# A change to a kernel

A Trainium2 kernel in Tile. Each change is traced through the code before it is run; then its result is given, and at the end why.

## The inputs

From the reference program:

~~~python
D_MODEL = 1024
BATCH = 1
SEQ = 128
DEPTH = 1
DEC_BATCH = 1
DEC_SEQ = 1024
PAST_LEN = 128
GRID_W = 64
GLA_HEADS = 4
GLA_DK = D_MODEL // 16
GLA_DV = D_MODEL // 8
GLA_LOWRANK = 16
GLA_GATE_NORM = 16.0
HGRN_HEADS = 4
HGRN_EXPAND = D_MODEL // 8
HGRN_DV = D_MODEL // 8
GLA_KW = GLA_HEADS * GLA_DK
GLA_VW = GLA_HEADS * GLA_DV
HGRN_KW = HGRN_HEADS * HGRN_EXPAND
HGRN_VW = HGRN_HEADS * HGRN_DV
IN_SIZES = (GLA_KW, GLA_KW, GLA_VW, GLA_VW, 2 * GLA_LOWRANK, HGRN_KW, 2 * HGRN_KW, HGRN_VW, HGRN_VW)
IN_WIDTH = GLA_KW * 2 + GLA_VW * 2 + 2 * GLA_LOWRANK + HGRN_KW * 3 + HGRN_VW * 2
FFN_HIDDEN = ((8 * D_MODEL // 3 + 127) // 128) * 128
CONV_W = 3
CHUNK = 16
EPS = 1e-6
kernel_name = 'hybrid_gla_hgrn2_diffusion_step'
_drawn_inputs = setup_inputs
def setup_inputs(seed: int = 0) -> dict:
    key = jax.random.key(seed)
    ks = jax.random.split(key, 24)
    n = lambda i, shape: jax.random.normal(ks[i], shape, jnp.float32)
    return {
        'x_prompt': n(0, (BATCH, SEQ, D_MODEL)),
        'x_sample': n(1, (DEC_BATCH, DEC_SEQ, D_MODEL)),
        'state_gla': 0.5 * n(2, (DEC_BATCH, DEPTH, 2, GLA_HEADS, GLA_DK, GLA_DV)),
        'state_hgrn': 0.5 * n(3, (DEC_BATCH, DEPTH, 2, HGRN_HEADS, HGRN_EXPAND, HGRN_DV)),
        'c': n(4, (DEC_BATCH, D_MODEL)),
        'c_ctx': n(5, (D_MODEL,)),
        'w_ada': 0.5 * D_MODEL ** -0.5 * n(6, (DEPTH, D_MODEL, 6 * D_MODEL)),
        'b_ada': 0.02 * n(7, (DEPTH, 6 * D_MODEL)),
        'norm1': 1.0 + 0.02 * n(8, (DEPTH, D_MODEL)),
        'norm2': 1.0 + 0.02 * n(9, (DEPTH, D_MODEL)),
        'w_in': D_MODEL ** -0.5 * n(10, (DEPTH, D_MODEL, IN_WIDTH)),
        'w_gla_up': GLA_LOWRANK ** -0.5 * n(11, (DEPTH, 2, GLA_LOWRANK, GLA_KW)),
        'b_gla': 0.1 * n(12, (DEPTH, 2, GLA_KW)),
        'hgrn_lb': 0.5 * n(13, (DEPTH + 1, 2, HGRN_KW)),
        'gla_norm': 1.0 + 0.02 * n(14, (DEPTH, GLA_DV)),
        'hgrn_norm': 1.0 + 0.02 * n(15, (DEPTH, HGRN_DV)),
        'w_out': D_MODEL ** -0.5 * n(16, (DEPTH, D_MODEL, D_MODEL)),
        'w_ffn_up': D_MODEL ** -0.5 * n(17, (DEPTH, D_MODEL, 2 * FFN_HIDDEN)),
        'ffn_conv': (CONV_W * CONV_W) ** -0.5 * n(18, (DEPTH, CONV_W, CONV_W, 2 * FFN_HIDDEN)),
        'b_ffn_conv': 0.02 * n(19, (DEPTH, 2 * FFN_HIDDEN)),
        'w_ffn_down': FFN_HIDDEN ** -0.5 * n(20, (DEPTH, FFN_HIDDEN, D_MODEL)),
        'final_norm': 1.0 + 0.02 * n(21, (D_MODEL,)),
    }
def setup_inputs(seed=0):
    import zlib
    import numpy as np
    out = dict(_drawn_inputs(seed))
    spreads = {}
    factors = {'state_gla': 8.0,
     'state_hgrn': 7.513,
     'norm2': 8.0,
     'gla_norm': 8.0,
     'hgrn_norm': 8.0,
     'b_ffn_conv': 8.0,
     'final_norm': 2.749}
    for name, (base, spread) in spreads.items():
        noise = np.random.default_rng([zlib.crc32(name.encode()), seed]).standard_normal(out[name].shape)
        drawn = base * np.exp(spread * noise) if base else spread * noise
        out[name] = __import__('jax').numpy.asarray(drawn.astype(out[name].dtype))
    for name, factor in factors.items():
        out[name] = (out[name] * factor).astype(out[name].dtype)
    return out
~~~

## The kernel

This version passes the check below. Parts that the changes do not touch are left out, as marked.

~~~python
from contextlib import ExitStack, nullcontext
from itertools import chain
import concourse.bass as bass
import concourse.tile as tile
from concourse import mybir
from concourse._compat import with_exitstack
F32 = mybir.dt.float32
F32R = mybir.dt.float32r
BF16 = mybir.dt.bfloat16
U8 = mybir.dt.uint8
AF = mybir.ActivationFunctionType
ALU = mybir.AluOpType
PSUM = bass.MemoryType.PSUM
DRAM = bass.MemoryType.DRAM
P = 128
D = 1024
NS = 1024
NT = 1152
NTILE = 9
KT = 8
BL = 384
# ... lines 22 to 40 left out
def kernel_body(ctx: ExitStack, tc: tile.TileContext, ins, outs, stop=None):
    nc = tc.nc
    y_prompt, y_sample, new_gla, new_hgrn = outs
    def pool(stack, name, bufs, space=None, side=None):
        kw = {} if space is None else {"space": space}
        if side is not None:
            kw["side"] = side
        return stack.enter_context(tc.tile_pool(name=name, bufs=bufs, reuse_waits="tile", **kw))
    mm = nc.tensor.matmul
# ... lines 50 to 52 left out
    def split_lo(eng, out, full, hi):
        return eng.tensor_tensor(out, full, hi.bitcast(F32), op=ALU.subtract)
# ... lines 55 to 67 left out
    scr_merged = [[dram.tile([P, 2, 2, BL], F32, name=f"scr_m{p}_{b}") for b in range(3)] for p in range(4)]
# ... lines 69 to 79 left out
    slots = {"w": [wpa], "raw": [rawp], "n": 0, "fixed": None, "raws": [], "hold": False, "held": []}
# ... lines 81 to 83 left out
    def next_raw():
        slots["raws"].append(slots["raws"].pop(0))
        return slots["raws"][-1]
    def load_w(srcs, shape, eng):
        if slots["fixed"]:
            raw = next_raw()
            hi, lo = slots["fixed"].pop(0)
            slots["fixed"].append((hi, lo))
        else:
            wp = turn("w")
            raw = turn("raw").tile([P] + shape, F32, name="raw", tag="raw")
            hi = wp["h"].tile([P] + shape, F32R, name="wh", tag="wh")
            lo = wp["l"].tile([P] + shape, F32R, name="wl", tag="wl")
        if isinstance(srcs, (list, tuple)):
            n = shape[-1] // len(srcs)
            for i, src in enumerate(srcs):
# ... lines 100 to 102 left out
        def split():
            nc.scalar.activation(hi, raw, AF.Copy)
            split_lo(eng, lo, raw, hi)
        if slots["hold"]:
            slots["held"].append(split)
        else:
            split()
        return hi, lo
    def split_w_out(f):
        for i, t in enumerate(load_w(w_out[f * P : (f + 1) * P, :], [D], nc.gpsimd)):
            nc.gpsimd.dma_start(scr_wo[f][:, i, :], t.bitcast(F32))
    def reload_w_out(f):
        slots["n"] += 1
        wp = turn("w")
        hi = wp["h"].tile([P, D], F32R, name="wh", tag="wh")
        lo = wp["l"].tile([P, D], F32R, name="wl", tag="wl")
        for i, t in enumerate((hi, lo)):
            nc.sync.dma_start(t.bitcast(F32), scr_wo[f][:, i, :])
        return hi, lo
    def w_cols(wap, c, eng):
        return load_w(wap[:, c : c + P].rearrange("(k p) c -> p k c", p=P), [KT, P], eng)
    def w_rows(wap, r, eng):
        return load_w(wap[r * P : (r + 1) * P, :], [D], eng)
    def w_wide(wap, cs, eng):
        n = 2 * P // len(cs)
        return [
            load_w(
                [wap[i * 512 : (i + 1) * 512, c : c + n].rearrange("(k p) c -> p k c", p=P) for c in cs],
                [4, 2 * P],
                eng,
            )
            for i in range(2)
        ]
    w_in = ins["w_in"][0]
    w_out = ins["w_out"][0]
    w_up = ins["w_ffn_up"][0]
# ... lines 139 to 146 stand in the diff
    def seq_w_out(*fs):
        for f in fs:
            stored.add(len(seq))
# ... lines 150 to 156 stand in the diff
            seq_cols(1024 + (2 * tau + i) * P)
        for c in (2080, 2592, 1568):
            seq_cols(c + tau * P)
        if tau == 0:
            seq_wide(3104)
        seq_w_out(2 * tau, 2 * tau + 1)
    seq_cols(3616)
    for c in (2080, 2592, 1568):
        seq_cols(c + 2 * P)
    seq_wide(3104 + 2 * P)
    seq_w_out(4, 5)
    seq_cols(3616 + P)
    for c in (2080, 2592, 1568):
        seq_cols(c + 3 * P)
    seq_w_out(6, 7)
    seq_cols(3616 + 2 * P)
    def held_cols():
        slots["hold"] = True
        w = w_cols(w_in, 3616 + 3 * P, nc.gpsimd)
        slots["hold"] = False
        return w
    seq.append((1, held_cols))
    n_in = len(seq)
    for f in (0, 1, 2, 7):
        seq.append((1, lambda f=f: reload_w_out(f)))
    seq.append((1, lambda: reload_w_out(0)))
    n_out = len(seq)
    lo_t, hi_t, lo_f, hi_f = slice(0, 512), slice(512, NS), slice(0, 512), slice(512, D)
    def row(c, fs):
        return w_down[c * P : (c + 1) * P, fs]
    PRODUCTS = {
        1: lambda j: (scr_g[2 * j][:, lo_t], row(2 * j, lo_f)),
        2: lambda j: (scr_g[2 * j + 1][:, lo_t], row(2 * j + 1, lo_f)),
# ... lines 190 to 198 left out
    def seq_product(p):
        for j in range(NPAIR):
            seq.append((1, lambda j=j: load_pair(p, j)))
    for p in (1, 2, 6):
        seq_product(p)
    seq.append((0, lambda: split_prompt()))
    for f in range(NHID):
        seq.append((1, lambda f=f: w_rows(w_down, f, nc.vector)))
    for p in (7, 5, 4, 3):
        seq_product(p)
    pos = {"used": 0, "issued": 0, "got": [], "end": n_in + 3, "slots": 3}
    def prefetch_w(limit=99):
        slots = 0
        k = pos["used"]
        while k < pos["end"] and slots + seq[k][0] <= min(limit, pos["slots"]):
            slots += seq[k][0]
            if k >= pos["issued"]:
                pos["got"].append(seq[k][1]())
                pos["issued"] = k + 1
            k += 1
    def next_w():
        prefetch_w()
        while pos["used"] in stored:
            pos["used"] += 1
            prefetch_w()
        pos["used"] += 1
        return pos["got"][pos["used"] - 1]
    def next_ws(n):
        prefetch_w()
        pos["used"] += n
        return pos["got"][pos["used"] - n : pos["used"]]
    es_ps1 = ExitStack()
    ps_mm = pool(es_ps1, "ps_mm", 2, PSUM)
    ps_lv = pool(es_ps1, "ps_lv", 2, PSUM)
    ps_x = pool(es_ps1, "ps_x", 1, PSUM)
    ps_o = pool(es_ps1, "ps_o", 2, PSUM)
    ps_a = pool(es_ps1, "ps_a", 1, PSUM)
    es_h = ExitStack()
    hp = pool(es_h, "h1", 48, side="right")
    es1 = ExitStack()
    pjp = pool(es1, "pj", 13)
    es0 = ExitStack()
    rowp = pool(es0, "rows", 1)
    wap_ = pool(es0, "wa", 12)
    xp = pool(es0, "x", 3)
    tp = pool(es0, "t", 7)
    crow = rowp.tile([16, P], F32, name="crow")
    nc.sync.dma_start(crow[0:8, :], ins["c_ctx"].rearrange("(k p) -> k p", p=P))
    nc.sync.dma_start(crow[8:16, :], ins["c"].rearrange("o (k p) -> (o k) p", p=P))
    nc.sync.dma_start(ident, ins["ident"])
    modr = {}
    def load_bias(gi, g):
        nc.vector.memset(modr[g], 0.0)
        t = modr[g][:, :]
        pitch = list(t.ap[0])[0]
        for v in range(2):
            dst = bass.AP(t.tensor, t.offset + v * pitch, [[32 * pitch, 4], [1, 512]])
            nc.scalar.dma_start(dst, ins["b_ada"][0, gi * 2048 : (gi + 1) * 2048].rearrange("(j n) -> j n", j=4))
    csil = rowp.tile([16, P], F32, name="csil")
    nc.scalar.activation(csil, crow, AF.Sigmoid)
    nc.vector.tensor_tensor(csil, csil, crow, op=ALU.mult)
    cT = mixc.tile([P, KT, 32], F32, name="cT")
    nc.vector.memset(cT, 0.0)
    pt = ps_x.tile([P, 512], F32, name="x", tag="x")
    nc.tensor.transpose(pt[:, 0:16], csil, ident[0:16, 0:16])
    nc.vector.tensor_copy(cT[:, :, 0:2], pt[:, 0:16].rearrange("p (v k) -> p k v", v=2))
    def ada_cols(g, js, dst):
        pt = ps_x.tile([P, 4, P], F32, name="x", tag="x")
        for q in range(4):
            nc.tensor.transpose(pt[:, q, :], modr[g][:, q * P : (q + 1) * P], ident)
        for jj, j in enumerate(js):
            nc.vector.tensor_copy(dst[:, 4 * jj : 4 * jj + 4, :], pt[:, :, 32 * j : 32 * j + 2])
    vrow = rowp.tile([P, P], F32, name="vrow")
    nc.vector.memset(vrow, 0.0)
    r = 0
    col = {}
    for nm, ap, n in (
        ("norm1", ins["norm1"].rearrange("o (k p) -> (o k) p", p=P), 8),
        ("norm2", ins["norm2"].rearrange("o (k p) -> (o k) p", p=P), 8),
        ("b_gla", ins["b_gla"].rearrange("o d (k p) -> (o d k) p", p=P), 4),
        ("lb", ins["hgrn_lb"].rearrange("l d (k p) -> (l d k) p", p=P), 16),
        ("gla_norm", ins["gla_norm"], 1),
        ("hgrn_norm", ins["hgrn_norm"], 1),
        ("conv_b", ins["b_ffn_conv"].rearrange("o (k p) -> (o k) p", p=P), 44),
    ):
        nc.scalar.dma_start(vrow[r : r + n, :], ap)
        col[nm] = r
        r += n
    vcol = const.tile([P, P], F32, name="vcol")
    x_in = {}
    begun = {}
    def chain_on(key, fn):
        with tc.issue_after(begun[key].ins) if key in begun else nullcontext():
            begun[key] = fn()
        return begun[key]
    def load_x(t):
        x_in[t] = (xp if t > 5 else wap_).tile([P, D], F32, name="xt", tag="xt" if t > 5 else "wa")
        chain_on("sp", lambda: nc.sync.dma_start(x_in[t], x_src(t)))
    def load_weight(n):
        def fn():
            prefetch_w(n)
            return anchor["load"]
        chain_on("sp", fn)
    def pmm(*args, **kw):
        return chain_on("pe", lambda: mm(*args, skip_group_check=True, **kw))
    def pturn(out, in_, by):
        return chain_on("pe", lambda: nc.tensor.transpose(out, in_, by))
    def rstd_of(sq_pool, x, tag, junk=None):
        if junk is None:
            junk = sq_pool.tile([P, D], BF16, name="junk", tag="junk" + tag, bufs=1)
        st = sq_pool.tile([P, 2], F32, name="st", tag="st" + tag, bufs=4)
        nc.scalar.activation(junk, x, AF.Square, accum_out=st[:, 0:1])
        nc.vector.tensor_scalar(st[:, 0:1], st[:, 0:1], 1.0 / D, EPS, op0=ALU.mult, op1=ALU.add)
        anchor["pow"] = nc.gpsimd.tensor_tensor(st[:, 1:2], st[:, 0:1], mhalf[:, 0:1], op=ALU.pow)
        return st
# ... lines 314 to 321 stand in the diff
        t = modA[i][:, :]
# ... lines 323 to 329 stand in the diff
    for j in range(2):
        nc.vector.tensor_tensor(
            sel[:, 2 * j : 2 * j + 2], ident[:, 32 * j : 32 * j + 2], ident[:, 64 + 32 * j : 66 + 32 * j], op=ALU.add
        )
    pt = ps_x.tile([P, 512], F32, name="x", tag="x")
    pturn(pt[:, 0:P], vrow, ident)
    nc.vector.tensor_copy(vcol, pt[:, 0:P])
    pieces_of = {}
    def load_piece(i, kt):
        wa = pieces_of[i, kt] = wap_.tile([P, 2, 512], F32, name="wa", tag="wa")
# ... lines 340 to 357 stand in the diff
        nc.vector.tensor_copy(b1[i], pt[:, :, 0:2])
        for v in range(2):
            nc.vector.scalar_tensor_tensor(
                s1[i][:, :, v],
                pt[:, :, 2 + v],
                one_c[:, 0:1],
                vcol[:, col["norm1"] + 4 * i : col["norm1"] + 4 * i + 4],
                op0=ALU.add,
                op1=ALU.mult,
            )
    lbt = mixc.tile([P, 4, 8], F32, name="lbt")
    l0 = vcol[:, col["lb"] : col["lb"] + 8]
    l1 = vcol[:, col["lb"] + 8 : col["lb"] + 16]
    nc.vector.tensor_tensor(lbt[:, 0, :], l0, l1, op=ALU.max)
    nc.vector.tensor_tensor(lbt[:, 1, :], l0, lbt[:, 0, :], op=ALU.subtract)
    nc.vector.tensor_tensor(lbt[:, 2, :], l1, lbt[:, 0, :], op=ALU.subtract)
    nc.scalar.activation(lbt[:, 1:3, :], lbt[:, 1:3, :], AF.Exp)
    nc.vector.tensor_tensor(lbt[:, 3, :], lbt[:, 1, :], lbt[:, 2, :], op=ALU.add)
    nc.vector.reciprocal(lbt[:, 3, :], lbt[:, 3, :])
    lb_c = mixc.tile([P, 8], F32, name="lb_c")
    om_c = mixc.tile([P, 8], F32, name="om_c")
    nc.vector.tensor_tensor(lb_c, lbt[:, 1, :], lbt[:, 3, :], op=ALU.mult)
    nc.vector.tensor_tensor(om_c, lbt[:, 2, :], lbt[:, 3, :], op=ALU.mult)
    h1h = [[hp.tile([P, BL], F32R, name=f"h1h{k}", tag="h") for _ in range(3)] for k in range(KT)]
    h1l = [[hp.tile([P, BL], F32R, name=f"h1l{k}", tag="h") for _ in range(3)] for k in range(KT)]
    def new_pj(nm):
        return pjp.tile([P, BL], F32, name=nm, tag="pj")
    def evac(ps, nm, scale=1.0):
        t = new_pj(nm)
        nc.scalar.activation(t, ps, AF.Copy, scale=scale)
        return t
    first_q, first_k = {}, {}
    wlr = rowp.tile([P, KT, 32], F32, name="wlr")
    turned_x, kept_t, lr_sum = {}, {}, {}
    def turn_x(g, kt):
        pool_, tag = ((ps_o, "o"), (ps_lv, "lv"))[kt % 2]
        pt = turned_x[g, kt] = pool_.tile([P, BL], F32, name="x", tag=tag)
        for i in range(3):
            pturn(pt[:, i * P : (i + 1) * P], x_in[3 * g + i][:, kt * P : (kt + 1) * P], ident)
    kept_x = {}
    def keep_x(g, kt, act=False):
# ... lines 399 to 406 stand in the diff
        if act:
            nc.scalar.activation(dst, turned_x[g, kt], AF.Copy)
        else:
            nc.vector.tensor_copy(dst, turned_x[g, kt])
        turned_x[g, kt] = dst
    def modulate(g, kt, act, lo_eng):
        src = turned_x[g, kt]
        t = kept_t[g, kt] = tp.tile([P, BL], F32, name="tt", tag="tt")
        for c0, c1, v in [(0, BL, 1)] if g < 2 else [(0, 2 * P, 1), (2 * P, BL, 0)]:
            s_, b_ = s1[kt // 4][:, kt % 4, v : v + 1], b1[kt // 4][:, kt % 4, v : v + 1]
            if act:
                nc.scalar.activation(t[:, c0:c1], src[:, c0:c1], AF.Identity, scale=s_, bias=b_)
            else:
                nc.vector.tensor_scalar(t[:, c0:c1], src[:, c0:c1], s_, b_, op0=ALU.mult, op1=ALU.add)
# ... lines 421 to 538 stand in the diff
    mraw = wap_.tile([P, 7, P], F32, name="mraw", tag="wa")
    chain_on("sp", lambda: nc.sync.dma_start(mraw, ins["masks"]))
    with tc.issue_after(begun["lo"].ins):
        nc.vector.tensor_copy(masks, mraw)
        for j in range(0, P, LB):
            nc.vector.tensor_copy(low_masks[j : j + LB], mraw[j : j + LB, 0:NLOW, j : j + LB])
    es0.close()
    s2 = const.tile([P, KT, 2], F32, name="s2")
    b2 = const.tile([P, KT, 2], F32, name="b2")
    gate1, conv_c, last_head, w_late, again = {}, [], [], {}, {}
    vp = pool(es1, "v", 4)
    fbp = pool(es1, "fb", 2)
    kp = pool(es1, "k", 2)
    ktp = pool(es1, "kt", 2)
    mp = pool(es1, "m15", 3)
    stp = pool(es1, "stt", 23)
    qp = pool(es1, "q", 5)
    sp = pool(es1, "s", 8)
    op_ = pool(es1, "on", 3)
    sm = pool(es1, "small", 4)
    BN = [slice(b * BL, (b + 1) * BL) for b in range(3)]
    ORDER = (2, 1, 0)
    T_ORDER = (6, 7, 8, 3, 4, 5, 0, 1, 2)
    def proj_d_steps(w, b, done):
        hi, lo = w
        ps = ps_mm.tile([P, BL], F32, name="mm", tag="mm")
        n = 0
        for kt in range(KT):
            for a, h in ((hi, h1h), (hi, h1l), (lo, h1h)):
                anchor["fill"] = mm(ps, a[:, kt, :], h[kt][b], start=(n == 0), stop=(n == 23))
                n += 1
            if kt == KT - 1:
                done(ps)
            yield 3 * BL
    def proj_t_steps(w, t, done):
        ps = ps_mm.tile([P, 2 * P], F32, name="mm", tag="mm")
        ts_ = slice(t % 3 * P, (t % 3 + 1) * P)
        n = 0
        for kt in range(KT):
            hi, lo = w[kt // 4]
            for h, a in ((h1h, hi), (h1h, lo), (h1l, hi)):
                anchor["fill"] = mm(
# ... lines 581 to 583 left out
            if kt == KT - 1:
                done(ps)
            yield 3 * 2 * P
    def cols_steps(into, nm, scale=1.0):
        w = next_w()
        for b in ORDER:
            def done(ps, b=b):
                into[b] = evac(ps, nm, scale)
            yield from proj_d_steps(w, b, done)
    def v_steps(into):
        w = next_w()
        vs = [vp.tile([P, NTILE, P], F32, name="v", tag="v") for _ in range(2)]
        into.extend(vs)
# ... lines 597 to 601 left out
    def g_steps(into, norm_col):
        w = next_w()
        for b in range(3):
            def done(ps, b=b):
# ... lines 606 to 611 left out
                into[b] = g
            yield from proj_d_steps(w, b, done)
    D_COLS, V_COLS = 9 * KT * BL, 3 * NTILE * KT * 2 * P
# ... lines 615 to 617 left out
    for n in range(6):
# ... lines 619 to 621 left out
        u.tau = n
        u.heads = [(0, 64), (64, P)] if u.gla else [(0, P)]
        u.q, u.k, u.f, u.bb = {}, {}, {}, {}
        u.v, u.g = [], [{} for _ in u.heads]
        u.tot, u.res, u.stf, u.stb = {}, {}, {}, {}
        groups.append(u)
# ... lines 628 to 631 left out
    def fill_steps():
        early = []
        for f in range(2):
            early.append(qp.tile([P, 2, BL], F32R, name="me", tag="Q"))
# ... lines 636 to 639 left out
        conv_c.append(late.tile([P, 396], F32, name="convc"))
# ... lines 641 to 660 left out
        ws = dict(enumerate(pos["got"][pos["used"] : pos["used"] + 2]))
# ... lines 662 to 669 left out
        ms.append(load_merged(0, 3))
# ... lines 671 to 681 left out
        for b in range(2):
            if b == 1:
                ms = [load_merged(b, p) for p in range(4)]
            for i in range(3):
# ... lines 686 to 688 left out
                ts_ = slice(i * P, (i + 1) * P)
                pss = {}
                for half, f in FIRST if t == 0 else [(half, f) for half in range(2) for f in range(7)]:
                    cs = slice(half * 512, (half + 1) * 512)
                    if f == 0:
                        pss[half] = ps_mm.tile([P, 512], F32, name="mm", tag="mm")
                    ps = pss[half]
                    for n, (a, wi) in enumerate(((0, 0), (0, 1), (1, 0))):
                        lhs = early[f][:, a, ts_] if b == 0 and f < 2 else ms[f // 2][:, f % 2, a, ts_]
                        anchor["fill"] = mm(ps, lhs, ws[f][wi][:, cs], start=(f + n == 0), stop=(f == 6 and n == 2))
# ... lines 699 to 723 left out
    def part_cols(into, nm, scale=1.0):
        parts.append((cols_steps, (into, nm, scale), D_COLS))
    def part_v(into):
        parts.append((v_steps, (into,), V_COLS))
    def part_g(n):
        u = groups[n]
        for i in range(len(u.heads)):
            parts.append((g_steps, (u.g[i], col["gla_norm" if u.gla else "hgrn_norm"]), D_COLS))
# ... lines 732 to 734 left out
    for n in range(2, 6):
        part_g(n - 2)
        m = groups[n]
        for into, nm in ((m.f, "fj"), (m.bb, "bj"), (m.q, "qj")):
            part_cols(into, nm)
# ... lines 740 to 744 left out
    parts.append((fill_steps, (), FILL_COLS))
    def all_steps():
        for fn, args, _ in parts:
# ... lines 748 to 750 left out
    def start_group(u):
        if u.gla:
            u.wup = wupp.tile([P, 2, P], F32, name="wup4", tag="wup")
            nc.sync.dma_start(u.wup, ins["w_gla_up_pad"][u.tau])
            src = [
                ins["state_gla"][0, 0, d, 2 * u.tau : 2 * u.tau + 2].rearrange("h k v -> (h k) v") for d in range(2)
            ]
            u.new = lambda d: new_gla[0, 0, d, 2 * u.tau : 2 * u.tau + 2].rearrange("h k v -> (h k) v")
# ... lines 759 to 764 left out
    def gates(u, b):
        fb = fbp.tile([P, 2, BL], F32, name="fb", tag="fb")
        k = kp.tile([P, 2, BL], F32, name="k", tag="k")
        if u.gla:
# ... lines 769 to 771 left out
            for d in range(2):
                ps = ps_o.tile([P, BL], F32, name="o", tag="o")
                mm(ps, u.wup[:, d, :], lrs, start=True, stop=True)
                bc = vcol[:, col["b_gla"] + 2 * d + u.tau : col["b_gla"] + 2 * d + u.tau + 1]
                first = nc.scalar.activation(k[:, d, :], ps, AF.Abs, bias=bc)
                pss.append(ps)
                bcs.append(bc)
            with tc.issue_after(first.ins), after("sigmoid"):
# ... lines 780 to 804 left out
    def levels(u, b, fb, k, k0):
        q = u.q[b]
        Q = qp.tile([P, 2, BL], F32, name="Q", tag="Q")
        Qf_, kf_, ff_ = flat(Q), flat(k), flat(fb)
        nc.vector.tensor_tensor(Q, fb, q.unsqueeze(1).to_broadcast([P, 2, BL]), op=ALU.mult)
        S = [sp.tile([P, 3, P], F32, name="S", tag="S") for _ in u.heads]
# ... lines 811 to 843 left out
        def burst(*parts):
            widths = [LB << max(lev - NLOW, 0) for lev, _, _ in parts]
            pss = [ps_lv.tile([P, 3 * sum(widths)], F32, name="lv", tag="lv") for _ in u.heads]
            strips, at = [], 0
            for w in widths:
                strips.append([ps[:, at : at + 3 * w].rearrange("p (i n) -> p i n", i=3) for ps in pss])
                at += 3 * w
            last = anchor.get("paced")
            with tc.high_priority(offset=BURST_AHEAD):
                for (lev, keys, src), got in zip(parts[::-1], strips[::-1]):
                    for i in range(3):
                        for j in range(P // LB):
                            js = slice(j * LB, (j + 1) * LB)
                            for ps, (r0, r1) in zip(got, u.heads):
                                with tc.issue_after(last.ins) if last is not None else nullcontext():
                                    last = mm(
# ... lines 860 to 867 left out
        def keep(lev, strip):
            for S_, SL_, ps in zip(S, SL, strip):
# ... lines 870 to 880 left out
        (diag, s0), last = burst((-1, k0, q), (0, k_0, Q))
        for SL_, ps in zip(SL, diag):
# ... lines 883 to 886 left out
        for lev in (1, 3, 5):
# ... lines 888 to 895 left out
            if lev == 3:
                for S_, SL_ in zip(S, SL):
# ... lines 898 to 905 left out
    def state_steps(u, b, k):
        tl = u.tot[b]
        for i in (2, 1, 0):
# ... lines 909 to 915 left out
            kts = ktp.tile([P, 2, P], F32, name="kt", tag="kt")
            d0, d1 = need[0], need[-1] + 1
            nc.scalar.activation(kts[:, d0:d1, :], pk[:, d0:d1, :], AF.Copy)
            yield "product", 0
            for d in need:
                for v, (r0, r1) in zip(u.v, u.heads):
                    anchor["mm"] = mm(pu[r0:r1, d, :], kts[:, d, r0:r1], v[:, c, :], start=True, stop=True, skip_group_check=True)
# ... lines 923 to 946 left out
    def out_first(u, i, b):
        r0, r1 = u.heads[i]
        S, Q = u.res[b][0][i], u.res[b][1]
        po = ps_o.tile([P, 3, P], F32, name="o", tag="o")
        for j in range(3):
            c = 3 * b + j
            o = po[:, j, :]
            cs = slice(j * P, (j + 1) * P)
            anchor["mm"] = mm(o, S[:, j, :], u.v[i][:, c, :], start=True, stop=(c == 8))
            if c < 8:
                mm(o, Q[r0:r1, 1, cs], u.stf[c][r0:r1, :], start=False, stop=False)
                anchor["mm"] = mm(o, Q[r0:r1, 0, cs], u.stb[c][r0:r1, :], start=False, stop=True)
        return out_norm(u, po)
    def out_norm(u, po):
        on = (pjp if u is groups[5] else op_).tile([P, 3, P], F32, name="on", tag="pj" if u is groups[5] else "on")
# ... lines 962 to 969 left out
    def out_inter(u, b):
        Q = u.res[b][1]
        pos_ = [ps_o.tile([P, 3, P], F32, name="o", tag="o") for _ in u.heads]
        for j in range(2 if b == 2 else 3):
            c = 3 * b + j
            for d, st in ((1, u.stf[c]), (0, u.stb[c])):
                for po, (r0, r1) in zip(pos_, u.heads):
                    anchor["mm"] = mm(
# ... lines 978 to 985 left out
    def out_scores(u, b, pos_):
        for S_, v, po in zip(u.res[b][0], u.v, pos_):
            for j in range(3):
                anchor["mm"] = mm(
# ... lines 990 to 993 left out
    def out_second(u, i, b, on):
# ... lines 995 to 1010 left out
        f = 2 * u.tau + i if u.gla else 4 + u.hd
        for j, part in enumerate((hi, lo)):
            nc.gpsimd.dma_start(scr_merged[f // 2][b][:, f % 2, j, :], part.bitcast(F32))
        merged_done.add((f, b))
    def out_steps(u):
        if u.gla:
            for b, (first, second) in enumerate(((7, 9), (10, 12), (15, 17)) if u.tau == 0 else ((9, 11), (12, 14), (15, 17))):
                yield "half", first
                pos_ = out_inter(u, b)
                yield "full", first
                ons = out_scores(u, b, pos_)
                for i, on in enumerate(ons):
# ... lines 1023 to 1025 left out
        before = None
# ... lines 1027 to 1039 left out
        def step(self, kind, slot=99):
# ... lines 1041 to 1047 left out
    ada_todo = [(g, kt, half) for g in "BC" for kt in range(KT) for half in range(2)]
    ada_ps = {}
    ada_open = []
    def ada_load(spare=False):
        if ada_todo:
            g, kt, half = ada_todo.pop(0)
# ... lines 1054 to 1057 left out
                piece = rawp.tile([P, 4, 256], F32, name="raw", tag="raw")
# ... lines 1059 to 1061 left out
            ada_open.append((g, kt, half, piece))
    def ada_product():
        if not ada_open:
            return
        g, kt, half, piece = ada_open.pop(0)
        if kt == 0 and half == 0:
            ada_ps[g] = ps_a.tile([P, 512], F32, name="ada", tag="ada")
        for j in range(4):
            mm(
                ada_ps[g][32 * j : 32 * j + 32, half * 256 : (half + 1) * 256],
                cT[:, kt, :],
                piece[:, j, :],
                start=(kt == 0 and half == 0),
                stop=(kt == KT - 1 and half == 1),
                skip_group_check=True,
            )
        if kt == KT - 1 and half == 1:
# ... lines 1079 to 1082 left out
    def drain(it):
        for _ in it:
# ... lines 1085 to 1096 left out
    for n, u in enumerate(groups):
# ... lines 1098 to 1102 left out
        if n == 5:
            anchor.pop("paced")
        for bi, b in enumerate(ORDER):
            fb, k, k0 = ready
            lv = levels(u, b, fb, k, k0)
            for slot in range(8):
                at = 8 * bi + slot
                last = anchor["mm"] = next(lv)
# ... lines 1111 to 1124 left out
                for part in range(2):
                    with tc.issue_after(last.ins):
                        if part == 0:
                            states.step("keys")
                            if n == 5:
                                while slots["held"]:
                                    slots["held"].pop(0)()
# ... lines 1132 to 1135 left out
                    stream(goal, None if n == bi == 0 else anchor["mm"] if n == 5 else last)
                    if n < 5 and slot % 2 == 0 and part == 1:
                        anchor["paced"] = anchor["fill"]
            drain(lv)
# ... lines 1140 to 1144 left out
    for it in (states, outs_):
        while it.next is not None:
            it.step(it.next[0])
            tail += 1
            stream(GOALS[6] + REST_COLS * tail / 13, anchor["mm"])
# ... lines 1150 to 1154 left out
    def run(eng, fn):
        if ran.get("free"):
            return fn()
        with tc.issue_after(ran[eng].ins) if eng in ran else nullcontext():
            ran[eng] = fn()
    UP0 = ("11", "12", "21", "22", "s1", "s2", "s4", "s3")
    def prepare_up():
# ... lines 1162 to 1172 left out
        def split(nm, place, keep):
# ... lines 1174 to 1177 left out
            for i, t in enumerate((hi, lo)):
# ... lines 1179 to 1228 left out
    def gate_bc(t, js, v):
        for half, j in enumerate(js):
            pt = ps_p.tile([P, 512], F32, name="x", tag="x")
            rr = 32 * j + v
            run("pe", lambda: mm(pt, ident[:, rr : rr + 1].to_broadcast([P, P]), modr["B"], start=True, stop=True))
# ... lines 1234 to 1243 left out
    pieces = (slice(0, 256), slice(256, 512))
    tmp = {i: accs[i][:, 0:1024].rearrange("p (k n) -> p k n", k=4) for i in accs}
    tt = nc.vector.tensor_tensor
# ... lines 1247 to 1265 left out
    def load_mh(t):
        mh = mhs_[t] = mhq.tile([P, 7, 2, P], F32R, name="mh", tag=f"mh{t % 2}")
        cs = slice((t - 6) * P, (t - 5) * P)
# ... lines 1269 to 1306 left out
    def turn2(k2):
        pt = turned[2, k2] = ps_p.tile([P, 2, 256], F32, name="x", tag="x")
        def fn():
            for h in range(2):
                kt = 2 * k2 + h
# ... lines 1312 to 1330 left out
    def head7(t):
        us[t] = ps_u.tile([P, D], F32, name="u", tag="u")
        ts_ = slice(t % 3 * P, (t % 3 + 1) * P)
        def fn():
            for n, (a, wi) in enumerate(((0, 0), (0, 1), (1, 0))):
                for cs in (slice(0, 512), slice(512, D)):
                    last = mm(
# ... lines 1338 to 1342 left out
    def heads(t, n0, n1):
        if n0 == 0:
            us[t] = ps_u.tile([P, D], F32, name="u", tag="u")
        def product(at):
            f = HEADS[t][at]
            for n, (a, wi) in enumerate(((0, 0), (0, 1), (1, 0))):
                lhs = last_head[2][:, a, (t - 6) * P : (t - 5) * P] if f == 7 else mhs_[t][:, f, a, :]
                for cs in (slice(0, 512), slice(512, D)):
                    last = mm(
# ... lines 1352 to 1354 left out
        for at in range(n0, n1):
# ... lines 1356 to 1389 left out
    for kt in range(0, KT, 2):
# ... lines 1391 to 1413 left out
    for kt in range(0, KT, 2):
# ... lines 1415 to 1443 left out
    for nm, fs in (("b22", (3, 4)), ("t2", (5, 6))):
        for x, f in zip("hl", fs):
# ... lines 1446 to 1488 left out
    wup = pool(ctx, "wup", 1)
# ... lines 1490 to 1499 left out
    HB["l"]["p"] = h2t.tile([P, KT, P], F32R, name="pl")
    gs = {}
    def next_slots(now, before22):
        for x in range(4):
            r2, r1 = [now["s1"], before22], [now["s4"], now["21"]]
            new = dict(zip(("21", "22"), r2 if x % 2 == 0 else r2[::-1]))
            new.update(zip(("11", "12"), r1 if x < 2 else r1[::-1]))
# ... lines 1507 to 1511 left out
    def last_pairs(plan):
        u = plan[-1]
        free = (set(range(9)) - set(u.values())).pop()
# ... lines 1515 to 1522 left out
    SLOT = plan_slots([dict(zip(("21", "22", "11", "12", "s1", "s4", "s2", "s3"), (6, 7, 4, 0, 3, 8, 2, 5)))])
# ... lines 1524 to 1537 left out
    def split_parts(c, names):
# ... lines 1539 to 1541 left out
        first = {"11": 0, "12": 0, "21": 2, "22": 2, "s1": 0, "s4": 1, "s2": 1, "s3": 3}[names[0]]
        raw = flat(t[:, first : first + len(ss)])
# ... lines 1544 to 1547 left out
        return lambda: nc.scalar.activation(hi, raw, AF.Copy), lambda eng: split_lo(eng, lo, raw, hi)
    def split_slots(c, names, eng):
        hi, lo = split_parts(c, names)
        hi()
        return lo(eng)
    def weight_sums(c, eng):
        r = {nm: at(c, nm) for nm in SLOT[c]}
        eng.tensor_tensor(r["s1"], r["21"], r["22"], op=ALU.add)
        eng.tensor_tensor(r["s2"], r["s1"], r["11"], op=ALU.subtract)
        eng.tensor_tensor(r["s4"], r["12"], r["s2"], op=ALU.subtract)
        return eng.tensor_tensor(r["s3"], r["11"], r["21"], op=ALU.subtract)
    def up_product(dst, c, a, b, start, stop, kts=range(4)):
        n = 3 * kts[0]
        for kt in kts:
            for x, y in (("h", "h"), ("h", "l"), ("l", "h")):
                last = mm(
# ... lines 1564 to 1573 left out
    W0 = {x: W0[:, i] for i, x in enumerate("hl")}
# ... lines 1575 to 1578 left out
    def load_first(nm, dst=None):
        for i, x in enumerate("hl"):
# ... lines 1581 to 1600 left out
    def prompt_work():
        for kt in range(KT):
# ... lines 1603 to 1612 left out
    def second_sum(to, a, b, op, eng):
        return eng.tensor_tensor(at(1, to), at(1, a), at(1, b), op=op)
# ... lines 1615 to 1624 left out
    def second_lo(*names, eng="pool"):
        run(eng, lambda: second[names](nc.vector if eng == "dve" else nc.gpsimd))
    def first_sums():
# ... lines 1628 to 1638 left out
        second_lo("11", "12", eng="dve")
    token_work()
    HB["h"]["p"] = again["late"].tile([P, KT, P], F32R, name="ph", tag="gate")
    copies = {"u2": u2p5[:, 0], "p5": u2p5[:, 1], "p1": p1_t}
    def conv_tiles(c):
# ... lines 1644 to 1649 left out
        used.append(ab)
# ... lines 1651 to 1665 left out
    def sum_copy(i, src):
        sums_todo.append(lambda: nc.gpsimd.dma_start(sums[i], src))
    def sum_add(i, src):
        for q in range(0, P, 32):
            qs = slice(q, q + 32)
            sums_todo.append(lambda qs=qs: nc.gpsimd.dma_start(sums[i][qs], src[qs], accum_op=ALU.add))
# ... lines 1672 to 1679 left out
    def conv_rows(u, ch, acc, ra=0, rb=NROW):
        wc = lambda t: convc[:, t * 44 + ch : t * 44 + ch + 1]
        bc = vcol[:, col["conv_b"] + ch : col["conv_b"] + ch + 1]
        anchor["rows"] = nc.scalar.activation(
# ... lines 1684 to 1721 left out
    def up(c, p, kts=range(4)):
# ... lines 1723 to 1726 left out
        chained(
            {
                1: lambda: up_product(X, c, "11", "b11", True, False),
                2: lambda: up_product(Z, c, "12", "b21", True, True),
                3: lambda: up_product(Y, c, "s4", "b22", False, True, kts),
# ... lines 1732 to 1743 left out
    def up_prompt(c, half):
        pk = pks[c]
        a, b = sorted(SLOT[c][f"{row}{half + 1}"] for row in (1, 2))
        def products():
            for kt in range(4):
                for n, (h, x) in enumerate((("h", "h"), ("h", "l"), ("l", "h"))):
                    last = mm(
# ... lines 1751 to 1773 left out
    def second_gate(c):
# ... lines 1775 to 1778 left out
        last = nc.gpsimd.tensor_tensor(accg, accg, accu, op=ALU.mult)
        nc.gpsimd.dma_start(scr_g[c], accg)
        if sums_todo and c > 0:
            with tc.issue_after(last.ins):
                sums_todo.pop(0)()
# ... lines 1784 to 1790 left out
    for c in range(NHID + 1):
# ... lines 1792 to 1795 left out
        if c == 0:
            u[0].append(ps_u.tile([P, NS], F32, name="u", tag="u"))
# ... lines 1798 to 1831 left out
        if c > 0:
            if last_c:
                up(c, 3, range(2))
            u[c].append(ps_u.tile([P, NS], F32, name="u", tag="u"))
# ... lines 1836 to 1847 left out
        if c == 0:
# ... lines 1849 to 1851 left out
            second_lo("s1", eng="dve")
# ... lines 1853 to 1873 left out
        if c == 0:
# ... lines 1875 to 1877 left out
            ran["act"] = anchor["rows"]
# ... lines 1879 to 1906 left out
    slots["fixed"] = [tuple(flat(W[k][:, a : a + 2]) for k in "hl") for a, _ in last_pairs(SLOT)]
# ... lines 1908 to 1910 left out
    pos.update(end=len(seq), slots=6)
# ... lines 1912 to 1929 left out
    def split_prompt():
        for c0 in range(0, NHID, 8):
# ... lines 1932 to 1935 left out
            cs = slice(c0, c0 + n)
# ... lines 1937 to 1955 left out
    def finish_root(t, first, parts=None):
        q = sq[t]
        nc.vector.tensor_scalar(q[:, 2:3], q[:, first : first + 1], 1.0 / D, EPS, op0=ALU.mult, op1=ALU.add)
        for i in parts or (1 - first,):
            nc.vector.scalar_tensor_tensor(q[:, 2:3], q[:, i : i + 1], 1.0 / D, q[:, 2:3], op0=ALU.mult, op1=ALU.add)
        nc.gpsimd.tensor_tensor(q[:, 3:4], q[:, 2:3], mhalf[:, 0:1], op=ALU.pow)
        nc.scalar.activation(ys[t][:, HF[first]], ys[t][:, HF[first]], AF.Copy, scale=q[:, 3:4])
    def finish_rest(t, first):
        y, q, last = ys[t], sq[t], 1 - first
# ... lines 1965 to 1968 left out
    def finish(t, first):
        finish_root(t, first)
        finish_rest(t, first)
# ... lines 1972 to 1976 left out
    def product(banks, start, stop, done, tail=0, head=0, beside={}, last=None):
        for js in ([tuple(range(head))] if head else []) + [(j,) for j in range(head, NPAIR - tail)] + ([tuple(range(NPAIR - tail, NPAIR))] if tail else []):
            ws = [next_w() for _ in js] if len(js) == 1 else next_ws(len(js))
            if js[0] in beside:
                beside[js[0]]()
            for i in range(4):
                ts_ = slice(i * P, (i + 1) * P)
                cols = pieces if last and i == 3 and js[-1] == NPAIR - 1 else (slice(0, 512),)
                for cs in cols:
                    for j, w in zip(js, ws):
                        for n, (a, b) in enumerate(((0, 0), (0, 1), (1, 0))):
                            with tc.issue_after(anchor["down"].ins) if j < head else nullcontext():
                                anchor["down"] = mm(
                                    banks[i][:, cs],
# ... lines 1991 to 2000 left out
    def copy_bank(into, nm):
        def done(i):
            into[i] = cp.tile([P, 512], F32, name=nm, tag=nm)
            nc.scalar.activation(into[i], xb[i], AF.Copy)
        return done
    def bank(pool_, nm):
        return [p.tile([P, 512], F32, name=nm, tag=nm) for p in pool_ for _ in range(2)]
# ... lines 2008 to 2012 left out
    def with_copy(t, half, src, into, op):
        def done(i):
            e = ep.tile([P, 512], F32, name="e", tag="e")
            nc.vector.tensor_tensor(e, src[i], into[i], op=op)
# ... lines 2017 to 2022 left out
    product(yb, True, True, with_copy(0, 0, yb, p1, ALU.add), beside=beside)
# ... lines 2024 to 2026 left out
    for c in range(NHID):
# ... lines 2028 to 2030 left out
        for n, (a, w) in enumerate(((g_ph, hi), (g_ph, lo), (g_pl, hi))):
            for half in range(2):
                mm(yb[half], a[:, c, :], w[:, HF[half]], start=(c == 0 and n == 0), stop=(c == NHID - 1 and n == 2))
# ... lines 2034 to 2054 left out
    def last_piece(i, cs):
        fs = slice(512 + cs.start, 512 + cs.stop)
# ... lines 2057 to 2064 left out
_INS = [
    "x_prompt", "x_sample", "state_gla", "state_hgrn", "c", "c_ctx", "w_ada", "b_ada", "norm1", "norm2",
    "w_in", "w_gla_up", "b_gla", "hgrn_lb", "gla_norm", "hgrn_norm", "w_out", "w_ffn_up", "ffn_conv",
# ... lines 2068 to 2089 left out
def build(nc, shapes, outs_kind="ExternalOutput", stop=None):
# ... lines 2091 to 2093 left out
    outs = [
        nc.dram_tensor(f"out_{i}_dram", s, F32, kind="ExternalOutput").ap() for i, (s, _) in enumerate(_OUTS)
# ... lines 2096 to 2098 left out
def kernel(**inputs):
# ... lines 2100 to 2105 left out
    arrays["w_gla_up_pad"] = _laid_out(arrays.pop("w_gla_up"))
# ... lines 2107 to 2109 left out
~~~

## The check

Each version is built for the chip and then run in the instruction-level simulator with its race detector on. The run must end, and the outputs must be finite and agree with the reference within bounds. A version can fail by a data race, a semaphore race, a deadlock, NaN or inf, wrong values, a read of memory that it has not written, or a refusal by the build. The simulator fills memory that was never written with NaN and refuses most reads of bytes that still belong to an earlier tile. Tile gives a tile its slot at its first write; tiles of one tag take their slots in the order in which the code first writes them, while other ready work may be reordered; a deadlock over slots is found when the kernel is built.

## Change 1, to the kernel above

~~~diff
--- before.py
+++ after.py
@@ -139,8 +139,8 @@
     w_down = ins["w_ffn_down"][0]
     w_ada = ins["w_ada"][0]
     seq = []
-    def seq_cols(c):
-        seq.append((1, lambda: w_cols(w_in, c, nc.gpsimd)))
+    def seq_cols(c, eng=nc.gpsimd):
+        seq.append((1, lambda: w_cols(w_in, c, eng)))
     def seq_wide(c, eng=nc.gpsimd):
         seq.append((2, lambda: w_wide(w_in, [c], eng)))
     stored = set()
@@ -150,7 +150,7 @@
             seq.append((1, lambda f=f: split_w_out(f)))
     for tau in range(2):
         seq_cols(tau * P)
-        seq_cols(256 + tau * P)
+        seq_cols(256 + tau * P, nc.gpsimd if tau else nc.vector)
         seq_wide(512 + 256 * tau, nc.gpsimd if tau else nc.vector)
     for tau in range(2):
         for i in range(2):
@@ -314,8 +314,6 @@
     def norm_x(t):
         st = rstd_of(tp, x_in[t], "p")
         nc.vector.tensor_scalar(x_in[t], x_in[t], st[:, 1:2], None, op0=ALU.mult)
-    for t in (6, 7, 8):
-        load_x(t)
     modA = [rowp.tile([P, 512], F32, name=f"modA{i}") for i in range(2)]
     for i in range(2):
         nc.vector.memset(modA[i], 0.0)
@@ -323,7 +321,7 @@
         pitch = list(t.ap[0])[0]
         for v in range(2):
             dst = bass.AP(t.tensor, t.offset + v * pitch, [[32 * pitch, 2], [1, 512]])
-            nc.scalar.dma_start(
+            nc.gpsimd.dma_start(
                 dst, ins["b_ada"][0, 0:2048].rearrange("(j h n) -> h j n", j=2, h=2)[i]
             )
     sel = rowp.tile([P, 4], F32, name="sel")
@@ -340,18 +338,20 @@
         src = w_ada[kt * P : (kt + 1) * P, 0:2048].rearrange("p (j h n) -> p h j n", j=2, h=2)[:, i]
         chain_on("sp", lambda: nc.sync.dma_start(wa, src))
     psA = {}
+    def ada_piece(i, kt):
+        if kt == 0:
+            psA[i] = ps_a.tile([P, 512], F32, name="ada", tag="ada")
+        for j in range(2):
+            r = 32 * j + 64 * (kt % 2) * i
+            pmm(psA[i][r : r + 32, :], cT[:, kt, :], pieces_of[i, kt][:, j, :], start=(kt <= i), stop=(kt >= KT - 1 - i))
     def ada_pair(i, k2):
-        if k2 == 0:
-            psA[i] = ps_a.tile([P, 512], F32, name="ada", tag="ada")
-        for a in range(2):
-            kt = 2 * k2 + a
-            for j in range(2):
-                r = 32 * (2 * a + j)
-                pmm(psA[i][r : r + 32, :], cT[:, kt, :], pieces_of[i, kt][:, j, :], start=(k2 == 0), stop=(k2 == 3))
+        for kt in (2 * k2, 2 * k2 + 1):
+            ada_piece(i, kt)
     s1 = [mixc.tile([P, 4, 2], F32, name=f"s1_{i}") for i in range(2)]
     b1 = [mixc.tile([P, 4, 2], F32, name=f"b1_{i}") for i in range(2)]
     def ada_first(i):
-        nc.vector.tensor_tensor(modA[i], psA[i], modA[i], op=ALU.add)
+        rows = slice(0, 64 + 64 * i)
+        nc.vector.tensor_tensor(modA[i][rows], psA[i][rows], modA[i][rows], op=ALU.add)
         pt = ps_x.tile([P, 4, 4], F32, name="x", tag="x")
         for q in range(4):
             pmm(pt[:, q, :], modA[i][:, q * P : (q + 1) * P], sel, start=True, stop=True)
@@ -399,8 +399,7 @@
         if g == 2:
             dst = new_pj("kept")
         elif kt % 2 == 0:
-            pool_, tag = (wap_, "wa") if (g, kt) == (0, 6) else (xp, "xt")
-            kept_x[g] = pool_.tile([P, 2, BL], F32, name="kept", tag=tag)
+            kept_x[g] = xp.tile([P, 2, BL], F32, name="kept", tag="xt")
             dst = kept_x[g][:, 0]
         else:
             dst = kept_x[g][:, 1]
@@ -421,118 +420,129 @@
         hi = h1h[kt][g]
         nc.scalar.activation(hi, t, AF.Copy)
         begun["lo"] = split_lo(lo_eng, h1l[kt][g], t, hi)
-    def lr_products(g, i):
+    def lr_products(g, kts):
         ps = ps_x.tile([P, BL], F32, name="x", tag="x")
-        for j in range(4):
-            kt = 4 * i + j
-            pmm(ps[32 * j : 32 * j + 32, :], wlr[:, kt, :], kept_t.pop((g, kt)), start=True, stop=True)
-        if i == 0:
+        for kt in kts:
+            j = kt % 4
+            pmm(
+                ps[32 * j : 32 * j + 32, :],
+                wlr[:, kt, :],
+                kept_t.pop((g, kt)),
+                start=(kt - kts[0] < 4),
+                stop=(kts[-1] - kt < 4),
+            )
+        if g not in lr_sum:
             lr_sum[g] = new_pj("lr")
             nc.scalar.activation(lr_sum[g], ps, AF.Copy)
         else:
             nc.vector.tensor_tensor(lr_sum[g], ps, lr_sum[g], op=ALU.add)
+        if kts[-1] == KT - 1:
             nc.scalar.dma_start(scr_lr[g], lr_sum[g])
-    def half_product(ps, w, g, kt):
+    def product_kt(ps, w, g, kt, first, last):
         hi, lo = w
         for n, (a, h) in enumerate(((hi, h1h), (hi, h1l), (lo, h1h))):
-            pmm(ps, a[:, kt, :], h[kt][g], start=(kt % 4 + n == 0), stop=(kt % 4 == 3 and n == 2))
-    def half_banks(g, i):
-        pool_, tag = (ps_lv, "lv") if i == 1 and g == 1 else (ps_mm, "mm")
-        return [pool_.tile([P, BL], F32, name=tag, tag=tag) for _ in range(2)]
-    def half_done(g, i, n, ps):
+            pmm(ps, a[:, kt, :], h[kt][g], start=(kt == first and n == 0), stop=(kt == last and n == 2))
+    def new_banks():
+        return [ps_mm.tile([P, BL], F32, name="mm", tag="mm") for _ in range(2)]
+    def sum_done(g, n, ps):
         into, nm, scale = ((first_q, "qj", 0.125), (first_k, "kj", 1.0))[n]
-        if i == 0:
+        if g not in into:
             into[g] = evac(ps, nm, scale)
         else:
             nc.vector.scalar_tensor_tensor(into[g], ps, scale, into[g], op0=ALU.mult, op1=ALU.add)
     for kt in range(4):
         load_piece(0, kt)
+    for t in (6, 7, 8):
+        load_x(t)
     load_weight(1)
-    for kt in (4, 5):
+    for kt in range(4, KT):
         load_piece(0, kt)
     load_weight(2)
-    for kt in (6, 7):
-        load_piece(0, kt)
     chain_on("sp", lambda: nc.sync.dma_start(wlr, w_in[:, 1536:1568].rearrange("(k p) c -> p k c", p=P)))
-    for t in (3, 4, 5, 0, 1, 2):
+    for t in (3, 4, 5):
         load_x(t)
     for kt in range(KT):
         load_piece(1, kt)
+    for t in (0, 1, 2):
+        load_x(t)
     wq = next_w()
     wk = pos["got"][1]
     for t in (6, 7, 8):
         norm_x(t)
     ada_pair(0, 0)
-    for kt in range(4, 8):
+    ada_pair(0, 1)
+    for kt in range(4, KT):
         turn_x(2, kt)
         keep_x(2, kt)
-    ada_pair(0, 1)
+    ada_pair(0, 2)
     for kt in range(4):
         turn_x(2, kt)
-    ada_pair(0, 2)
     ada_pair(0, 3)
     ada_first(0)
-    banks = half_banks(2, 0)
+    banks = new_banks()
     for kt in range(4):
         modulate(2, kt, kt % 2 == 1, nc.vector)
-        for ps, w in zip(banks, (wq, wk)):
-            half_product(ps, w, 2, kt)
-    for n, ps in enumerate(banks):
-        half_done(2, 0, n, ps)
-    lr_products(2, 0)
+    for kt in range(4):
+        product_kt(banks[0], wq, 2, kt, 0, 3)
+    sum_done(2, 0, banks[0])
+    lr_products(2, range(4))
+    for kt in range(4):
+        product_kt(banks[1], wk, 2, kt, 0, 3)
+    sum_done(2, 1, banks[1])
     for t in (3, 4, 5):
         norm_x(t)
     for kt in range(4):
         turn_x(1, kt)
-    banks = half_banks(1, 0)
-    for kt in range(4):
-        modulate(1, kt, kt % 2 == 1, (nc.gpsimd, nc.vector)[kt % 2])
-        turn_x(1, 4 + kt)
-        keep_x(1, 4 + kt, kt % 2 == 1)
+        modulate(1, kt, kt % 2 == 1, nc.vector)
+    ada_pair(1, 0)
+    banks = new_banks()
+    def both(g, kt, first, last):
         for ps, w in zip(banks, (wq, wk)):
-            half_product(ps, w, 1, kt)
+            product_kt(ps, w, g, kt, first, last)
+    def turn_keep(kt):
+        turn_x(1, kt)
+        keep_x(1, kt, kt % 2 == 1)
+    turn_keep(4)
+    both(1, 0, 0, 3)
+    ada_pair(1, 1)
+    turn_keep(5)
+    both(1, 1, 0, 3)
+    turn_keep(6)
+    turn_keep(7)
+    ada_pair(1, 2)
+    both(1, 2, 0, 3)
+    ada_pair(1, 3)
+    both(1, 3, 0, 3)
     for n, ps in enumerate(banks):
-        half_done(1, 0, n, ps)
-    lr_products(1, 0)
-    for t in (0, 1, 2):
-        norm_x(t)
-    ada_pair(1, 0)
-    for kt in range(4):
+        sum_done(1, n, ps)
+    ada_first(1)
+    lr_products(1, range(4))
+    for g in (2, 1):
+        banks = new_banks()
+        for kt in range(4, KT):
+            modulate(g, kt, kt == 5 or (g == 2 and kt == 7), nc.vector)
+        for kt in range(4, KT):
+            both(g, kt, 4, KT - 1)
+        for n, ps in enumerate(banks):
+            sum_done(g, n, ps)
+        if g == 2:
+            for t in (0, 1, 2):
+                norm_x(t)
+            lr_products(2, range(4, KT))
+            for kt in range(4):
+                turn_x(0, kt)
+                modulate(0, kt, kt == 2, (nc.gpsimd, nc.vector)[kt % 2])
+    for kt in range(4, KT):
         turn_x(0, kt)
-    ada_pair(1, 1)
-    for kt in range(4):
         modulate(0, kt, kt % 2 == 1, (nc.gpsimd, nc.vector)[kt % 2])
-        turn_x(0, 4 + kt)
-        keep_x(0, 4 + kt, kt % 2 == 1)
-    banks = half_banks(0, 0)
-    for kt in range(4):
-        if kt == 0:
-            ada_pair(1, 2)
-        if kt == 2:
-            ada_pair(1, 3)
-        if kt == 3:
-            ada_first(1)
-        for ps, w in zip(banks, (wq, wk)):
-            half_product(ps, w, 0, kt)
-    for n, ps in enumerate(banks):
-        half_done(0, 0, n, ps)
-    lr_products(0, 0)
-    for g in (2, 1, 0):
-        banks = half_banks(g, 1)
-        for kt in range(4, 8):
-            modulate(g, kt, kt % 2 == 1, nc.vector)
-        for n, ps in enumerate(banks):
-            if g == 0:
-                for kt in range(4, 8):
-                    half_product(ps, (wq, wk)[n], g, kt)
-                half_done(g, 1, n, ps)
-        if g > 0:
-            for kt in range(4, 8):
-                for ps, w in zip(banks, (wq, wk)):
-                    half_product(ps, w, g, kt)
-            for n, ps in enumerate(banks):
-                half_done(g, 1, n, ps)
-        lr_products(g, 1)
+    lr_products(1, range(4, KT))
+    banks = new_banks()
+    for n, w in enumerate((wq, wk)):
+        for kt in range(KT):
+            product_kt(banks[n], w, 0, kt, 0, KT - 1)
+        sum_done(0, n, banks[n])
+        if n == 0:
+            lr_products(0, range(KT))
     with tc.issue_after(begun["sp"].ins):
         next_w()
     begun["sp"] = anchor["load"]
~~~

### Trace

1. The diff, hunk by hunk.
   - `seq_cols` gains `eng`; the second `seq` entry (columns 256) now splits its low half on `nc.vector`.
   - The early `load_x` of tiles 6, 7, 8 leaves its place; the `modA` bias DMAs move from scalar to gpsimd.
   - `ada_piece` replaces the body of `ada_pair`: `psA` (tag "ada", one bank), row base `32*j + 64*(kt%2)*i`.
   - `ada_first` adds only rows `0:64+64*i`.
   - `keep_x` puts every non-`g == 2` tile in `xp`, tag "xt".
   - `lr_products` takes a range of `kt`: `ps_x`, `kept_t`, `lr_sum`, `scr_lr`.
   - `half_product`, `half_banks` and `half_done` become `product_kt`, `new_banks` and `sum_done`, all in `ps_mm`.
   - The load order on the "sp" chain and the order of norms, turns, modulations and products are rewritten: tags "wa", "xt", "o", "lv", "mm", "x", "pj", "tt".

2. Weight entry. `lambda: w_cols(w_in, c, eng)` binds both parameters per call, so there is no late-binding slip. The subtraction runs on VectorE with SBUF operands, the form `seq_wide(..., nc.vector)` already passes for another entry. `wq = next_w()` sees costs 1, 1, 2 against 3 slots, so it stops after entry 1, and `pos["got"][1]` exists because `load_weight(2)` issued it.

3. Do the `ada` products accumulate correctly? For i=0 the rows are 0 and 32 for every kt, with start at kt=0 only and stop at kt=7. For i=1 even kt uses rows 0 and 32, odd kt rows 64 and 96, with start at kt 0 and 1, stop at 6 and 7. The Trainium skill's PSUM page puts the zero region of a `first_mm` at the bank times the quadrants written. Each matmul writes one 32-row quadrant over all 512 columns, so no start clears another quadrant's sum.

4. Are rows 64 to 127 of `psA[0]` read, being unwritten? `ada_first(0)` reads `rows = slice(0, 64)`. The other rows of `modA[0]` hold the `memset` zeros, since the bias DMA fills only rows 0, 1, 32 and 33. `sel` adds rows 64 and up as zeros. The read of unwritten PSUM is closed by that slice.

5. Bias DMA on gpsimd. Same shapes and dtype, an SBUF destination, partition steps in dim 0; the preceding `memset` on the same tile is ordered by Tile. Legal.

6. Tag "wa", 12 slots. First writes: pieces (0,0) to (0,7) take 8, x 3, 4, 5 make 11, (1,0) makes 12. Pieces (1,1) to (1,7) wait for (0,0) to (0,6), freed by the first `ada_pair(0, ...)` calls, which need nothing later on "sp". x0 takes (0,7); x1 and x2 take slots freed by (1,0), (1,1) or x3 to x5, all used on PE before any use of x0 to x2. No cycle here.

7. Tag "xt", 3 slots: x6, x7, x8, then kept tiles at (1,4) and (1,6). The x tiles end at `turn_x(2, 3)`, before those. Closed; `keep_x(0, ...)` is no longer called.

8. Transpose banks. `turn_x(2, 0..3)` holds two "o" and two "lv" banks until `modulate(2, 0..3)`; those need `ada_first(0)`, which uses "ada" and "x" only. Later turns take a bank at a time as `modulate` or `keep_x` frees it.

9. Tag "tt" in `tp`. `tp = pool(es0, "t", 7)` is not altered, and `modulate` does `t = kept_t[g, kt] = tp.tile([P, BL], F32, name="tt", tag="tt")`. A tile is freed only after its last access, the matmul in `lr_products` that uses `kept_t.pop((g, kt))`. Do seven slots suffice in the new order?
   - `modulate(2, 0..3)`: 4 live, ended by `lr_products(2, range(4))`.
   - `modulate(1, 0..3)`: at most 8 requested; the last takes a slot that the preceding `lr_products(2, ...)` frees. Ended by `lr_products(1, range(4))`.
   - Loop g=2: `modulate(2, 4..7)`, 4 live, ended by `lr_products(2, range(4, KT))`.
   - Still g=2: `modulate(0, 0..3)`, 4 live. Their last reader is the matmul in `lr_products(0, range(KT))`, near the end.
   - Loop g=1: `modulate(1, 4)`, `(1, 5)`, `(1, 6)` make 7 live. `modulate(1, 7)` asks for an eighth.

10. Can one of the seven be freed before (1,7) is written? Tiles (0,0) to (0,3) wait for the last `lr_products`. Tiles (1,4) to (1,6) wait for `lr_products(1, range(4, KT))`, printed after the `for kt in range(4, KT)` loop of `turn_x(0, kt)` and `modulate(0, ...)`. Before those, PE must run `both(1, 7, 4, KT - 1)`, which reads `h1h[7][1]`, written by `nc.scalar.activation(hi, t, AF.Copy)` from the very tile (1,7).

11. Could the scheduler hoist the `lr` matmul for (1,4) in front of `both(1, 7)`? Every such matmul goes through `pmm`, i.e. `chain_on("pe", ...)`, whose `tc.issue_after(begun[key].ins)` ties it behind the preceding PE instruction. The chain forbids the hoist. The loop closes: tile (1,7) needs a slot, the slot needs an `lr` matmul, that matmul follows `both(1, 7)`, and `both(1, 7)` needs tile (1,7).

12. A second count agrees. The tail runs `product_kt(banks[0], wq, 0, kt, 0, KT - 1)` for all 8 kt before `lr_products(0, range(KT))`. Kt 7 needs the tile of `modulate(0, 7)`, while (0,0) to (0,6) remain unreleased: 8 tiles against 7, a cycle by itself. The removed code ran `lr_products(g, i)` after each four, so at most four tiles had to stay live together.

13. Remaining places. In `lr_products(0, range(8))` start holds for kt 0 to 3 and stop for kt 4 to 7, so quadrant j sums kt=j and j+4; sound. `new_banks` uses two "mm" banks, evacuated by `sum_done` before the following pair. "pj" sees 4 kept tiles plus 9 results, 13 for 13 slots. `both` reads `banks` at call time, which is rebound first each time.

14. Weighing. Numerics, PSUM flags and the other pools hold on the printed lines. The "tt" slots do not: an eighth live tile is demanded of seven, inside a fixed PE order, on every schedule. It should be found as a slot deadlock when the kernel is built, before any value is computed. The forecast is a deadlock.

Verdict before the run: it deadlocks (chance of passing: 5 in 100).

### Result

The version deadlocked.

~~~text
DeadlockException: Deadlock detected!
Tile wup4_2379 (needed by I-2380, InstDMACopy from kernel.py::764) is waiting for a slot of tag 'wup' of pool 'wup' (bufs=1); all of that tag's slots are held by wup4_942.
Tile wh_891 (needed by I-894, InstActivation from kernel.py::104) is waiting for a slot of tag 'wh' (without tag= or offset=, a tile's tag is its name) of pool 'wh' (bufs=3); all of that tag's slots are held by wh_306, wh_320, wh_885.
Tile raw_1582 (needed by I-1585, InstDMACopy from kernel.py::102) is waiting for a slot of tag 'raw' (without tag= or offset=, a tile's tag is its name) of pool 'raw' (bufs=2); all of that tag's slots are held by raw_1034, raw_890.
Tile tt_749 (needed by I-750, InstTensorScalarPtr from kernel.py::419) is waiting for a slot of tag 'tt' (without tag= or offset=, a tile's tag is its name) of pool 't' (bufs=7); all of that tag's slots are held by tt_707, tt_715, tt_723, tt_731, tt_737, tt_741, tt_745.
If the tiles on a line above must be live at the same time, raise bufs= for their tag or give some of them another tag.
  line 2117, in kernel: build(nc, {n: (a.shape, mybir.dt.from_np(a.dtype)) for n, a in arrays.items()})
  line 2107, in build: with tile.TileContext(nc, schedule_with_timeline_sim=True) as tc:
~~~

## Trying a fix

Steps 9 to 11 found this fault: tt_749 is tile (1,7), written at line 419; the seven holders are (0,0) to (0,3), then (1,4) to (1,6). Step 12 covers the tail. The repair must release group 0's first four tiles before `modulate(1, 4)`, without an added slot.

~~~diff
--- before.py
+++ after.py
@@ -533,4 +533,5 @@
                 turn_x(0, kt)
                 modulate(0, kt, kt == 2, (nc.gpsimd, nc.vector)[kt % 2])
+            lr_products(0, range(4))
     for kt in range(4, KT):
         turn_x(0, kt)
@@ -543,5 +544,5 @@
         sum_done(0, n, banks[n])
         if n == 0:
-            lr_products(0, range(KT))
+            lr_products(0, range(4, KT))
     with tc.issue_after(begun["sp"].ins):
         next_w()
~~~

Group 0's first four tiles now end on the PE chain before (1,4) is written. Later (1,4) to (1,7) and (0,4) to (0,6) fill seven slots, and (0,7) waits only for `lr_products(1, range(4, KT))`, which precedes its users. `lr_sum[0]` is made by the first call and completed and stored by the second; the "pj" total stays 13. A hidden second fault in other reordered work remains the main risk, judged small. Chance of passing: 86 in 100.

The patched version passed the check.

The pass confirms that releasing (0,0) to (0,3) early clears the deadlock; the patched version was not run on a chip. It cures the fault, giving up group 0's single eight-tile `lr` sum for two bank reads. "must release" before `modulate(1, 4)` and "before (1,4) is written" are too strict: three slots remain, so of (1,4) to (1,7) only (1,7) needs a release, and one of the four tiles is enough for it. Likely an eighth slot would do, SBUF space permitting.

## Why change 1 failed

A slot comes back only after the tile's last access, here its last reader, and Tile needs a free slot at a new tile's first write. Where all slots of the tag are held and the "pe" `issue_after` chain puts the last reader of each holder behind work that needs the waiting tile, no schedule exists.

In the earlier passing kernel `lr_products(g, i)` ran after every four modulations, so at most four tiles had to be live.

On a chip. The build stops while the instructions are being ordered, so no program exists and nothing reaches a chip.

The trace in hindsight. The forecast was right, by the right cause. Steps 9 to 11 decided it, and the message shows the holders they counted. The second cycle, of step 12, was not shown separately; the patched version removes it too, since four of its eight tiles are released earlier. The pass supports steps 3, 4, 6 and 7 in the simulator, since those lines are kept; it tests none of them alone, and the failing version produced no values.

To carry over. When a change delays the last reader of a rotating tile, recount the tiles live together at each new first write against `bufs`, and check whether the releasing instruction is chained behind one that needs the tile still waiting for a slot.
